# A change to a kernel

A Trainium2 kernel in raw Bass. Each change is traced through the code before it is run; then its result is given, and at the end why.

## The inputs

From the reference program:

~~~python
D_MODEL = 2048
BATCH = 1
SEQ = 256
DEPTH = 2
DEC_BATCH = 1
DEC_SEQ = 32
PAST_LEN = 256
CHUNK = 64
N_MIXERS = 2
N_LRU_LAYERS = (DEPTH + 1) // 2
N_POOL_LAYERS = DEPTH // 2
D_RNN = D_MODEL
LRU_HEADS = 8
LRU_BLOCK = D_RNN // LRU_HEADS
CONV_WIDTH = 4
LRU_C = 8.0
POOL_WINDOWS = (2, 4, 8, 16)
POOL_GROUPS = 4
POOL_GROUP_DIM = D_MODEL // POOL_GROUPS
POOL_STATE = max(POOL_WINDOWS) - 1
MOE_GROUPS = 4
MOE_EXPERTS_PER_GROUP = 4
N_EXPERTS = MOE_GROUPS * MOE_EXPERTS_PER_GROUP
MOE_TOP_K = 2
D_EXPERT = 512
DEEPNORM_ALPHA = (2.0 * DEPTH) ** 0.25
DEEPNORM_BETA = (8.0 * DEPTH) ** -0.25
LN_EPS = 1e-5
kernel_name = "hawk_pool_hmoe_stream_step"
F32 = jnp.float32
~~~

The reference program's inputs, by name, type and shape:

~~~text
x_prompt: float32 [1, 256, 2048]
x_sample: float32 [1, 32, 2048]
state_lru_h: float32 [1, 1, 2048]
state_lru_conv: float32 [1, 1, 3, 2048]
state_pool: float32 [1, 1, 15, 2048]
lru_w_in: float32 [1, 2048, 4096]
lru_conv_w: float32 [1, 4, 2048]
lru_conv_b: float32 [1, 2048]
lru_w_a: float32 [1, 8, 256, 256]
lru_b_a: float32 [1, 8, 256]
lru_w_x: float32 [1, 8, 256, 256]
lru_b_x: float32 [1, 8, 256]
lru_lambda: float32 [1, 2048]
lru_w_out: float32 [1, 2048, 2048]
pool_w: float32 [1, 4, 512, 512]
pool_scale: float32 [1, 2048]
ln_g: float32 [2, 2, 2048]
ln_b: float32 [2, 2, 2048]
moe_router_g_w: float32 [2, 2048, 4]
moe_router_g_b: float32 [2, 4]
moe_router_e_w: float32 [2, 2048, 16]
moe_router_e_b: float32 [2, 16]
moe_w_gate_up: float32 [2, 16, 2048, 1024]
moe_w_down: float32 [2, 16, 512, 2048]
~~~

## The kernel

This version passes the check below. Parts that the changes do not touch are left out, as marked.

~~~python
import numpy as np
import concourse.bass as bass
# ... lines 3 to 8 stand in the diff
AX = mybir.AxisListType
D = 2048
KD = D // 128
TP, TS = 256, 32
T = TP + TS
TILES = [(0, 128), (128, 128), (256, 32)]
HEADS = 8
CW = 4
TG = TP + TS + CW - 1
SEAM = TP + CW - 2
UX = TG + CW - 1
NG, NE = 4, 4
FE = 512
KF = FE // 128
W = 96
MORE = T // (W + 1)
PW = 15
ALPHA = 4.0 ** 0.25
EPS = 1e-5
NSLOT, SLOT = 6, 4096
SLOT0 = 4
C_OUT = 3 * HEADS
# ... lines 31 to 41 stand in the diff
def dmas_of(n):
    return 2 if n < C_OUT and n % 3 == 2 else 1
def ready_at(n):
# ... lines 45 to 50 stand in the diff
    def start(self, i, per):
        self.i, self.per, self.n = i, per, 0
    def __call__(self, ins):
        self.n += 1
        ins.then_inc(self.sem, 1)
# ... lines 56 to 58 left out
def encoder_step(nc, A, O):
    ctx = ExitStack()
    with ctx:
        def sb(name, shape, dt=F32):
            return ctx.enter_context(nc.sbuf_tensor(name, shape, dt))
        def sem(name):
# ... lines 65 to 73 stand in the diff
        ident = sb("ident", [128, 128])
        ones = sb("ones", [128, 128])
        onesd = sb("onesd", [128, 128])
        before = sb("before", [128, 128])
        iota_i = sb("iota_i", [128, 128], I32)
# ... lines 79 to 85 stand in the diff
        half_bx = sb("half_bx", [128, KD])
# ... lines 87 to 100 left out
        gate4 = sb("gate4", [128, 3, 4])
# ... lines 102 to 110 left out
        slotno = sb("slotno", [128, 3, 1])
        route_f = sb("route_f", [128, 8])
        route_i = sb("route_i", [1, 2, 8], I32)
        ps = ctx.enter_context(nc.psum_tensor("ps", [128, 8, 512], F32))
        def carve(tensor, at, *shape):
            n = int(np.prod(shape))
            v = tensor[:, at:at + n]
# ... lines 118 to 148 stand in the diff
        lam_exp = sem("lam_exp")
        vself = sem("vself")
        tr_full = [sem(f"tr_full{i}") for i in range(4)]
# ... lines 152 to 164 left out
        var_ready = [sem(f"var_ready{i}") for i in range(4)]
# ... lines 166 to 172 stand in the diff
        ex_out = [sem(f"ex_out{i}") for i in two]
# ... lines 174 to 187 stand in the diff
        cst_done, cstT_full, cstT_ready = sem("cst_done"), sem("cstT_full"), sem("cstT_ready")
        pst_full, pst_copied = sem("pst_full"), sem("pst_copied")
        pext_ready, pool_diff = sem("pext_ready"), sem("pool_diff")
        out_st, out_y = sem("out_st"), sem("out_y")
# ... lines 192 to 198 left out
        def ring_at(n):
            return ring[:, slot_of(n), :]
        block = ctx.enter_context(nc.Block())
        @block.sync
        def _(eng):
# ... lines 204 to 207 left out
            def lru_head(h, hh, it):
                for j in range(3):
# ... lines 210 to 219 left out
                    else:
                        if it is not None:
                            need = eng.snap(it * 6 + (n - NSLOT + 1))
                            eng.wait_ge(chunks_done, need)
                        for a, w in enumerate((w_a, w_x)):
                            src = w[bass.ds(h * (256 * 256), 256 * 256)]\
                                .rearrange("(k p j) -> p k j", k=2, p=128)
                            eng.dma_start(dst[:, a * 512:(a + 1) * 512].rearrange("p (k j) -> p k j", k=2), src)\
                               .then_inc(ring_ready[slot_of(n)], 16)
# ... lines 229 to 234 left out
            for i in range(N_OUT):
                n = C_OUT + i
                eng.wait_ge(chunks_done, n - NSLOT + 1)
                eng.dma_start(ring_at(n).rearrange("p (k c) -> p k c", c=256), w_out[:, :, i * 256:(i + 1) * 256])\
# ... lines 239 to 250 stand in the diff
                        n += 1
            extra = 0
            for l, base in enumerate((C_MOE0, C_MOE1)):
# ... lines 254 to 261 stand in the diff
                    window_loads(l, eng.snap(w + 0), eng.snap(w + extra), base)
                eng.wait_ge(route_ready[l], 1)
                n_win = eng.value_load(route_i[0:1, l, 0:1], min_val=NG, max_val=NG + MORE)
                with eng.If(n_win > NG):
                    with eng.Fori(NG, n_win) as w:
# ... lines 267 to 270 left out
                if l == 0:
                    extra = eng.snap(n_win - NG)
# ... lines 273 to 279 left out
        def _(eng):
            eng.memset(ident[:, :], 0.0).then_inc(consts, 1)
            eng.memset(before[:, :], 1.0).then_inc(consts, 1)
            eng.memset(ones[:, :], 1.0).then_inc(consts, 1)
            eng.memset(onesd[:, :], 1.0 / D).then_inc(consts, 1)
            eng.wait_ge(consts, 4)
            eng.affine_select(out=ident[:, :], in_=ident[:, :], compare_op=ALU.not_equal, fill=1.0, base=0,
                              pattern=[[-1, 128]], channel_multiplier=1).then_inc(consts, 1)
# ... lines 288 to 299 stand in the diff
            rows(V_CW, A["lru_conv_w"].rearrange("l w (b p) -> (l w b) p", p=128))
            rows(V_CB, A["lru_conv_b"].rearrange("l (b p) -> (l b) p", p=128))
# ... lines 302 to 304 left out
            rows(V_LNG, A["ln_g"].rearrange("l j (b p) -> (l j b) p", p=128))
            rows(V_LNB, A["ln_b"].rearrange("l j (b p) -> (l j b) p", p=128))
# ... lines 307 to 320 stand in the diff
                        continue
                    i, q = n // 4, n % 4
                    t0, m = TILES[i]
                    eng.wait_ge(tr_full[which], n + 1)
# ... lines 325 to 327 left out
                    else:
# ... lines 329 to 344 stand in the diff
            eng.activation(mark[0:1, 31:32], tiny[0:1, 0:1], ACT.Copy).then_inc(ri_read, 1)
            with eng.Fori(0, HEADS // 2) as it:
                for hh in range(2):
                    h = it * 2 + hh
                    eng.wait_ge(chunks_done, it * 6 + (3 * hh + 1))
# ... lines 350 to 354 left out
                    eng.wait_ge(chunks_done, it * 6 + (3 * hh + 2))
                    eng.wait_ge(head_done, it * 2 + (hh + 1))
                    eng.activation(GS[:, :, 0:T], ps[:, 2:4, 0:T], ACT.Square).then_inc(gsq_ready, 1)
# ... lines 358 to 395 left out
            def moe(l):
# ... lines 397 to 402 left out
                if l == 0:
                    eng.wait_ge(cstT_full, 1)
                    eng.activation(cstT[:, :], ps[:, 2, 0:128], ACT.Copy).then_inc(cstT_ready, 1)
# ... lines 406 to 408 left out
                    for j, o in enumerate(dst):
                        eng.dma_start(o.rearrange("(b p) -> b p", p=128), cstT[j:128:8, :]).then_inc(out_st, 16)
# ... lines 411 to 432 stand in the diff
                if l == 0:
                    act_extra.append(eng.snap(n_win - NG))
            act_extra = []
# ... lines 436 to 449 stand in the diff
            layer_norm(3, 3)
            evacuate_x(3, False, range(12))
            eng.wait_ge(out_st, 160)
        @block.tensor
# ... lines 454 to 464 stand in the diff
                    t0, m = TILES[i]
                    if to_feature and q == 0:
                        eng.wait_ge(x_in[i], 16)
                    if n >= 4 and which in (0, 3):
                        eng.wait_ge((tr_act if n % 2 == 0 else tr_dve)[which], (n - 4) // 2 + 1)
                    elif n >= 4:
                        eng.wait_ge(tr_act[which], n - 3)
                    for b in range(4):
                        k = 4 * q + b
                        if to_feature:
                            last = nc.tensor.transpose(ps[:, 4 + n % 4, b * 128:b * 128 + m],
                                                       xtok[0:m, i, k * 128:(k + 1) * 128], ident[0:m, 0:m])
                        else:
# ... lines 478 to 495 stand in the diff
            with eng.Fori(0, HEADS // 2) as it:
                for hh in range(2):
                    for j in range(2):
                        n = 3 * hh + j
                        eng.wait_ge(ring_ready[slot_of(n)], it * (16 * dmas_of(n)) + ready_at(n))
                        if j == 1:
                            eng.wait_ge(gelu_done, it * 2 + (hh + 1))
                        wv = ring_at(n).rearrange("p (k c) -> p k c", c=256)
# ... lines 504 to 522 left out
            for i in range(N_OUT):
                n = C_OUT + i
                eng.wait_ge(ring_ready[slot_of(n)], ready_at(n))
                if i >= 3:
                    eng.wait_ge(z_ready[0], 2 * (i - 2))
                wv = ring_at(n).rearrange("p (k c) -> p k c", c=256)
                for b in range(2):
                    for k in range(KD):
                        last = mm(ps[:, (2 * i + b) % 6, 0:T], wv[:, k, b * 128:(b + 1) * 128], yT[:, k, :],
                                  start=(k == 0), stop=(k == KD - 1))
                last.then_inc(chunks_done, 1)
            def layer_norm(n):
                for k in range(KD):
                    eng.wait_ge(sq_ready[n], k + 1)
                    mm(ps[:, 6, 0:T], onesd[:, :], sq[:, k % 2, :], start=(k == 0), stop=(k == KD - 1))\
                        .then_inc(sq_used[n], 1)
# ... lines 539 to 544 stand in the diff
                    for k in range(KD):
                        if i == 0:
                            eng.wait_ge(x_ready[2 * l], k + 1)
                        last = mm(o, xT[:, k, t0:t0 + m], wrT[:, l, :, k], start=False, stop=(k == KD - 1))
                last.then_inc(lg_done[l], 1)
# ... lines 550 to 555 left out
                for j in range(3):
                    last = mm(ps[:, 1, 16:20], ones[:, :], Gh[:, j, :], start=(j == 0), stop=(j == 2))
                last.then_inc(cnt_done[l], 1)
                transpose_x(1 + l, False, range(4, 12))
                if l == 0:
                    eng.wait_ge(cst_done, 1)
# ... lines 562 to 632 stand in the diff
                    pe_extra.append(eng.snap(n_win - NG))
            pe_extra = []
            layer_norm(0)
# ... lines 636 to 649 stand in the diff
                eng.wait_ge(pool_diff, g + 1)
                eng.wait_ge(ring_ready[slot_of(n)], pe_extra[0] * 64 + ready_at(n))
                wv = ring_at(n)[:, 0:2048].rearrange("p (k j) -> p k j", k=4)
                if g >= 1:
                    eng.wait_ge(z_ready[2], 4 * g)
                for b in range(4):
                    for k in range(4):
# ... lines 657 to 663 stand in the diff
            eng.wait_ge(x_ready[3], KD)
            transpose_x(3, False)
        @block.vector
        def _(eng):
            V = nc.vector
            link = SelfOrder(eng, vself)
            TS_, TT_, STT = V.tensor_scalar, V.tensor_tensor, V.scalar_tensor_tensor
# ... lines 671 to 685 left out
            def signal(s, n=1):
                marks.append(0)
                c = len(marks)
                V.memset(mark[0:1, c:c + 1], 0.0).then_inc(s, n)
# ... lines 690 to 701 left out
            signal(gelu_done, 1)
# ... lines 703 to 712 stand in the diff
            TS_(half_bx[:, :], prmT[:, V_BX * KD:(V_BX + 1) * KD], 0.5, None, ALU.mult)
# ... lines 714 to 803 left out
            def moe(l):
# ... lines 805 to 868 left out
                for x in range(MORE):
                    link(TS_(t4[:, :], mbase[:, :], float(x), None, ALU.is_le))
                    link(TT_(t4[:, :], t4[:, :], gidx[:, :], ALU.mult))
# ... lines 872 to 914 stand in the diff
                eng.wait_ge(zall[1 + 2 * l], 1)
# ... lines 916 to 924 stand in the diff
                    STT(z[:, k, :], ps[:, b, 0:T], prmT[:, c:c + 1], z[:, k, :], ALU.mult, ALU.add)\
# ... lines 926 to 931 left out
            eng.wait_ge(x_ready[1], KD)
            Ls = PW + TP
            for g in range(NG):
                win = 2 << g
# ... lines 936 to 942 stand in the diff
# ... lines 943 to 946 left out
                    src = dst
# ... lines 948 to 966 left out
_INS = ["x_prompt", "x_sample", "state_lru_h", "state_lru_conv", "state_pool", "lru_w_in", "lru_conv_w", "lru_conv_b",
        "lru_w_a", "lru_b_a", "lru_w_x", "lru_b_x", "lru_lambda", "lru_w_out", "pool_w", "pool_scale", "ln_g", "ln_b",
        "moe_router_g_w", "moe_router_g_b", "moe_router_e_w", "moe_router_e_b", "moe_w_gate_up", "moe_w_down"]
_OUTS = [("y_prompt", (1, TP, D)), ("y_sample", (1, TS, D)), ("lru_h_prompt", (1, 1, D)),
# ... lines 971 to 977 left out
    A = {name: nc.dram_tensor(f"in_{name}", arrays[f"in_{name}"].shape, F32, kind="ExternalInput").ap() for name in _INS}
    O = {name: nc.dram_tensor(f"out_{name}", shape, F32, kind="ExternalOutput").ap() for name, shape in _OUTS}
# ... lines 980 to 982 left out
~~~

## The check

Each version is built for the chip and then run in the instruction-level simulator with its race detector on. The run must end, and the outputs must be finite and agree with the reference within bounds. A version can fail by a data race, a semaphore race, a deadlock, NaN or inf, wrong values, a read of memory that it has not written, or a refusal by the build. The simulator fills memory that was never written with NaN and refuses most reads of bytes that still belong to an earlier tile. The race detector takes semaphore waits and drains, with what follows from them, as order. Queue order serves between TensorE's matmuls and transposes, except in the row-tile case below; on another engine it does not order a compute instruction's write after an earlier compute instruction's read, whatever the distance. It also counts as data races, when nothing orders them, two engines on one PSUM bank and 32-partition quadrant, reads included; two matmuls from different row tiles of one tiling mode into one bank and quadrant; and two Pool instructions in which different Q7 cores both read or both write the same 16 partitions, the cores being counted from each operand's start partition. A wait on an engine's compute instruction covers its earlier compute instructions. Most reads of SBUF or PSUM bytes last written under another tensor's name are refused, padding included.

## Change 1, to the kernel above

~~~diff
--- before.py
+++ after.py
@@ -3,6 +3,7 @@
 from concourse import mybir
 from contextlib import ExitStack
 F32 = mybir.dt.float32
+F32R = mybir.dt.float32r
 I32 = mybir.dt.int32
 ALU = mybir.AluOpType
 ACT = mybir.ActivationFunctionType
@@ -31,11 +32,19 @@
 N_OUT = 8
 C_MOE0 = C_OUT + N_OUT
 PER_WIN = 24
+DN_WIN = 8
 C_POOL = C_MOE0 + NG * PER_WIN
 C_MOE1 = C_POOL + NG
-GU_DONE = [4, 8, 14, 20]
-DN_DONE = [10, 16, 22, 24]
+DONE_MOE0 = C_MOE0
+DONE_POOL = DONE_MOE0 + NG * DN_WIN
+DONE_MOE1 = DONE_POOL + NG
+NPART, PART = 4, 512
+PARTS_CHUNK = SLOT // PART
+PARTS_GU = 4 * PARTS_CHUNK
+PARTS_WIN = NE * PARTS_GU
 WINDOW_ORDER = [("gu", 0), ("gu", 1), ("dn", 0), ("gu", 2), ("dn", 1), ("gu", 3), ("dn", 2), ("dn", 3)]
+KINDS = [kind for kind, e in WINDOW_ORDER for _ in range(4 if kind == "gu" else 2)]
+WINDOW_POS = {we: sum(4 if k == "gu" else 2 for k, _ in WINDOW_ORDER[:i]) for i, we in enumerate(WINDOW_ORDER)}
 V_CW, V_CB, V_BA, V_BX, V_LAM, V_LNG, V_LNB, V_SCALE, V_H0, V_CONV0 = 0, 4, 5, 6, 7, 8, 12, 16, 17, 18
 def slot_of(n):
     return (n + SLOT0) % NSLOT
@@ -45,6 +54,7 @@
     return 16 * sum(dmas_of(m) for m in range(n % NSLOT, n + 1, NSLOT))
 LRU_LINKS = 28
 MOE_LINKS = 5
+CREDIT = 16
 class SelfOrder:
     def __init__(self, eng, sem):
         self.eng, self.sem, self.n, self.i, self.per = eng, sem, 0, None, 0
@@ -65,9 +75,9 @@
             return ctx.enter_context(nc.semaphore(name))
         ring = sb("ring", [128, NSLOT, SLOT])
         xT = sb("xT", [128, KD, T])
-        z = sb("z", [128, KD, T])
+        z = xT
         xtok = sb("xtok", [128, 3, D])
-        arena = sb("arena", [128, 7616])
+        arena = sb("arena", [128, 4096])
         prmT = sb("prmT", [128, 24 * KD])
         wrT = sb("wrT", [128, 2, 20, KD])
         brow = sb("brow", [1, 2, 20])
@@ -79,7 +89,7 @@
         iota_f = sb("iota_f", [128, 128])
         valid = sb("valid", [128, 3, 1])
         rcount = sb("rcount", [128, 16])
-        poolpre = sb("poolpre", [128, KD, PW])
+        poolpre = sb("poolpre", [128, PW, KD])
         cst = sb("cst", [128, KD, 8])
         cstT = sb("cstT", [128, 128])
         half_ba = sb("half_ba", [128, KD])
@@ -118,31 +128,35 @@
             names = " ".join("abc"[:len(shape)])
             kw = {"abc"[i]: s for i, s in enumerate(shape[1:], 1)}
             return v.rearrange(f"p ({names}) -> p {names}", **kw) if len(shape) > 1 else v
-        xg = carve(arena, 0, KD, W)
-        osb = carve(arena, 1536, D)
-        act = [carve(arena, 3584 + 384 * i, KF, W) for i in range(2)]
-        th = carve(arena, 4352, KF * W)
-        P = carve(arena, 5120, 3, W)
-        S = carve(arena, 5408, T)
-        gbc = carve(arena, 5696, NE, W)
-        grep = arena[:, 6080:7616].rearrange("p (i e c) -> p i e c", i=3, e=NE)
+        whi = sb("whi", [128, NPART, PART], F32R)
+        wlo = sb("wlo", [128, NPART, PART], F32R)
+        xhi = sb("xhi", [128, KD, W], F32R)
+        xlo = sb("xlo", [128, KD, W], F32R)
+        osb = carve(arena, 0, D)
+        act = [carve(arena, 2048 + 384 * i, KF, W) for i in range(2)]
+        th = carve(arena, 2816, FE)
+        P = carve(arena, 3328, 3, W)
+        S = carve(arena, 3616, T)
+        gslot = carve(arena, 3904, NE)
         prow = carve(sq[:, :, :].rearrange("p a t -> p (a t)"), 0, 3, 128)
-        wrow = [(arena[0:16, l * 2560:l * 2560 + 512].rearrange("k (p g) -> k p g", g=4),
-                 arena[0:16, l * 2560 + 512:(l + 1) * 2560].rearrange("k (p g) -> k p g", g=16)) for l in range(2)]
-        pstrow = arena[0:PW, 5120:5120 + D]
-        prow_out = arena[0:PW, 0:2 * D].rearrange("r (s d) -> r s d", s=2)
-        zf = z[:, :, :].rearrange("p k t -> p (k t)")
-        UC, GG, GS, TR, TX, AA, TL = [carve(zf, i * 2 * TG, 2, TG) for i in range(7)]
+        xTf = xT[:, :, :].rearrange("p k t -> p (k t)")
+        wbase = [arena, xTf]
+        wrow = [(b[0:16, 0:512].rearrange("k (p g) -> k p g", g=4),
+                 b[0:16, 512:2560].rearrange("k (p g) -> k p g", g=16)) for b in wbase]
+        pstrow = arena[0:120, 2560:2816].rearrange("r (a p) -> r a p", a=2)
+        prow_out = arena[0:2 * PW, 0:D]
+        UC, GG, GS, TR, TX, AA, TL = [carve(arena, i * 2 * TG, 2, TG) for i in range(7)]
         xtf = xtok[:, :, :].rearrange("p i d -> p (i d)")
         yT = carve(xtf, 0, KD, T)
         PX = PW + TP + PW + TS
         pext, pa, pb = [carve(xtf, i * 4 * PX, 4, PX) for i in range(3)]
         pdiff = [carve(xtf, 12 * PX + i * 4 * T, 4, T) for i in range(2)]
         x_in = [sem(f"x_in{i}") for i in range(3)]
-        prm_in, wr_in, pst_in = sem("prm_in"), sem("wr_in"), sem("pst_in")
+        prm_in, wr_in, pst_in, brow_in = sem("prm_in"), sem("wr_in"), sem("pst_in"), sem("brow_in")
         consts = sem("consts")
         ring_ready = [sem(f"ring_ready{i}") for i in range(NSLOT)]
         chunks_done = sem("chunks_done")
+        hi_ready, lo_ready, parts_used = sem("hi_ready"), sem("lo_ready"), sem("parts_used")
         init_tr = sem("init_tr")
         init_cp = sem("init_cp")
         derived = sem("derived")
@@ -166,7 +180,7 @@
         std_ready = [sem(f"std_ready{i}") for i in range(4)]
         norm_q = [sem(f"norm_q{i}") for i in range(4)]
         x_ready = [sem(f"x_ready{i}") for i in range(4)]
-        ax_ready = [sem(f"ax_ready{i}") for i in range(3)]
+        ax_ready = [sem(f"ax_ready{i}") for i in range(2)]
         two = range(2)
         lg_done = [sem(f"lg_done{i}") for i in two]
         ex_in = [sem(f"ex_in{i}") for i in two]
@@ -174,14 +188,13 @@
         oh_ready = [sem(f"oh_ready{i}") for i in two]
         cnt_done = [sem(f"cnt_done{i}") for i in two]
         route_ready = [sem(f"route_ready{i}") for i in two]
-        grep_ready = [sem(f"grep_ready{i}") for i in two]
         P_ready = [sem(f"P_ready{i}") for i in two]
         aux_full = [sem(f"aux_full{i}") for i in two]
         aux_act = [sem(f"aux_act{i}") for i in two]
         aux_dve = [sem(f"aux_dve{i}") for i in two]
         th_ready = [sem(f"th_ready{i}") for i in two]
-        gu_free = [sem(f"gu_free{i}") for i in two]
-        act_ready = [sem(f"act_ready{i}") for i in two]
+        gated = [sem(f"gated{i}") for i in two]
+        xhi_ready = [sem(f"xhi_ready{i}") for i in two]
         o_act = [sem(f"o_act{i}") for i in two]
         o_dve = [sem(f"o_dve{i}") for i in two]
         vmoe = [sem(f"vmoe{i}") for i in two]
@@ -239,12 +252,22 @@
                    .then_inc(ring_ready[slot_of(n)], 16)
             def window_loads(l, group, seq, base):
                 n = base
+                done = DONE_MOE0 if l == 0 else DONE_MOE1
                 for kind, e in WINDOW_ORDER:
                     for c in range(4 if kind == "gu" else 2):
                         w, per_expert, k = (gu_w[l], D * 2 * FE, 4) if kind == "gu" else (dn_w[l], FE * D, 2)
                         at = eng.snap(group * (NE * per_expert) + (e * per_expert + c * 128 * SLOT))
-                        need = eng.snap(seq * PER_WIN + (n - NSLOT + 1))
-                        eng.wait_ge(chunks_done, need)
+                        p = n - base
+                        last = (p - NSLOT) % PER_WIN
+                        before_w = 0 if p >= NSLOT else 1
+                        upto = KINDS[:last + 1]
+                        dn_need = eng.snap(seq * DN_WIN + (done + upto.count("dn") - before_w * DN_WIN))
+                        lo_need = eng.snap(seq * PARTS_WIN + (l * NG * PARTS_WIN + CREDIT + PARTS_CHUNK *
+                                           (upto.count("gu") - before_w * KINDS.count("gu"))))
+                        if KINDS[last] == "dn" or before_w:
+                            eng.wait_ge(chunks_done, dn_need)
+                        if KINDS[last] == "gu":
+                            eng.wait_ge(lo_ready, lo_need)
                         src = w[bass.ds(at, 128 * SLOT)].rearrange("(k p f) -> p k f", k=k, p=128)
                         dst = ring_at(n).rearrange("p (k f) -> p k f", k=k)
                         eng.dma_start(dst, src).then_inc(ring_ready[slot_of(n)], 16)
@@ -254,8 +277,12 @@
                 if l == 1:
                     for g in range(NG):
                         n = C_POOL + g
-                        need = eng.snap(extra * PER_WIN + (n - NSLOT + 1))
-                        eng.wait_ge(chunks_done, need)
+                        if g < 2:
+                            lo_need = eng.snap(extra * PARTS_WIN + (CREDIT + NG * PARTS_WIN - (1 - g) * PARTS_CHUNK))
+                            eng.wait_ge(lo_ready, lo_need)
+                        else:
+                            need = eng.snap(extra * DN_WIN + (DONE_POOL - 4 + (g - 1)))
+                            eng.wait_ge(chunks_done, need)
                         eng.dma_start(ring_at(n)[:, 0:2048].rearrange("p (k j) -> p k j", k=4), pool_w[g])\
                            .then_inc(ring_ready[slot_of(n)], 16)
                 with eng.Fori(0, NG) as w:
@@ -288,12 +315,20 @@
             eng.affine_select(out=before[:, :], in_=before[:, :], compare_op=ALU.is_gt, fill=0.0, base=0,
                               pattern=[[1, 128]], channel_multiplier=-1).then_inc(consts, 1)
             eng.iota(iota_i[:, :], pattern=[[1, 128]], base=0, channel_multiplier=0).then_inc(consts, 1)
-            for n in range(3):
+            for l in two:
+                eng.wait_ge(tr_full[1 + l], 12)
                 for k in range(KD):
-                    eng.wait_ge(x_ready[n], k + 1)
-                    eng.tensor_scalar(z[:, k, :], xT[:, k, :], ALPHA, None, ALU.mult).then_inc(ax_ready[n], 1)
+                    eng.tensor_scalar(xT[:, k, :], xT[:, k, :], ALPHA, None, ALU.mult).then_inc(ax_ready[l], 1)
         @block.scalar
         def _(eng):
+            for l in two:
+                eng.dma_start(wbase[l][0:16, 0:512],
+                              A["moe_router_g_w"][l].rearrange("(k p) g -> k (p g)", p=128)).then_inc(wr_in, 16)
+                eng.dma_start(wbase[l][0:16, 512:2560],
+                              A["moe_router_e_w"][l].rearrange("(k p) g -> k (p g)", p=128)).then_inc(wr_in, 16)
+            prows = A["state_pool"][0, 0].rearrange("r (k p) -> (r k) p", p=128)
+            for a in range(2):
+                eng.dma_start(pstrow[:, a, :], prows[a * 120:(a + 1) * 120, :]).then_inc(pst_in, 16)
             def rows(v, src):
                 r0, q = (v % 8) * KD, v // 8
                 eng.dma_start(prow[r0:r0 + src.shape[0], q, :], src).then_inc(prm_in, 16)
@@ -307,14 +342,6 @@
             rows(V_SCALE, A["pool_scale"].rearrange("l (b p) -> (l b) p", p=128))
             rows(V_H0, A["state_lru_h"].rearrange("l n (b p) -> (l n b) p", p=128))
             rows(V_CONV0, A["state_lru_conv"].rearrange("l n w (b p) -> (l n w b) p", p=128))
-            for l in two:
-                eng.dma_start(arena[0:16, l * 2560:l * 2560 + 512],
-                              A["moe_router_g_w"][l].rearrange("(k p) g -> k (p g)", p=128)).then_inc(wr_in, 16)
-                eng.dma_start(arena[0:16, l * 2560 + 512:(l + 1) * 2560],
-                              A["moe_router_e_w"][l].rearrange("(k p) g -> k (p g)", p=128)).then_inc(wr_in, 16)
-                eng.dma_start(brow[0:1, l, 0:4], A["moe_router_g_b"][l:l + 1, :]).then_inc(wr_in, 16)
-                eng.dma_start(brow[0:1, l, 4:20], A["moe_router_e_b"][l:l + 1, :]).then_inc(wr_in, 16)
-            eng.dma_start(pstrow, A["state_pool"][0, 0]).then_inc(pst_in, 16)
             def evacuate_x(which, to_feature, part):
                 for n in part:
                     if n % 2 and which in (0, 3):
@@ -329,16 +356,19 @@
                         o = xtok[0:m, i, q * 512:(q + 1) * 512]
                         s = ps[0:m, 4 + n % 4, :]
                     eng.activation(o, s, ACT.Copy).then_inc(tr_act[which], 1)
-            eng.wait_ge(init_tr, 1)
+            for l in two:
+                eng.dma_start(brow[0:1, l, 0:4], A["moe_router_g_b"][l:l + 1, :]).then_inc(brow_in, 16)
+                eng.dma_start(brow[0:1, l, 4:20], A["moe_router_e_b"][l:l + 1, :]).then_inc(brow_in, 16)
+            for l in two:
+                eng.wait_ge(init_tr, 1 + l)
+                eng.activation(wrT[:, l, :, :].rearrange("p j k -> p (j k)"), ps[:, 1 + l, 0:320], ACT.Copy)\
+                   .then_inc(init_cp, 1)
+            eng.wait_ge(init_tr, 3)
+            eng.activation(poolpre[:, :, :].rearrange("p r k -> p (r k)"), ps[:, 3, 0:KD * PW], ACT.Copy)\
+               .then_inc(init_cp, 1)
+            eng.wait_ge(init_tr, 4)
             eng.activation(prmT[:, 0:336], ps[:, 0, 0:336], ACT.Copy).then_inc(init_cp, 1)
             evacuate_x(0, True, range(12))
-            for l in two:
-                eng.wait_ge(init_tr, 2 + l)
-                eng.activation(wrT[:, l, :, :].rearrange("p j k -> p (j k)"), ps[:, 1 + l, 0:320], ACT.Copy)\
-                   .then_inc(init_cp, 1)
-            eng.wait_ge(init_tr, 4)
-            eng.activation(poolpre[:, :, :].rearrange("p k r -> p (k r)"), ps[:, 3, 0:KD * PW], ACT.Copy)\
-               .then_inc(init_cp, 1)
             eng.wait_ge(derived, 1)
             eng.activation(sp[1][:, :], sp[0][:, :], ACT.Exp, scale=-1.0).then_inc(lam_exp, 1)
             eng.activation(mark[0:1, 30:31], tiny[0:1, 0:1], ACT.Copy).then_inc(u_copied, 2)
@@ -411,22 +441,40 @@
                 eng.wait_ge(route_ready[l], 1)
                 n_win = eng.value_load(route_i[0:1, l, 0:1], min_val=NG, max_val=NG + MORE)
                 base = C_MOE0 if l == 0 else C_MOE1
+                done = DONE_MOE0 if l == 0 else DONE_MOE1
                 with eng.Fori(0, n_win) as w:
                     seq = w if l == 0 else w + act_extra[0]
-                    eng.wait_ge(aux_full[l], w * 22 + 1)
+                    def high_parts(e, part):
+                        n0 = base + WINDOW_POS["gu", e]
+                        for q in part:
+                            n, at = n0 + q // PARTS_CHUNK, q % PARTS_CHUNK
+                            if at == 0:
+                                eng.wait_ge(ring_ready[slot_of(n)], seq * 64 + ready_at(n))
+                            eng.wait_ge(parts_used, seq * PARTS_WIN + ((l * NG + 0) * PARTS_WIN + e * PARTS_GU + q + 1))
+                            eng.activation(whi[:, q % NPART, :], ring_at(n)[:, at * PART:(at + 1) * PART], ACT.Copy)\
+                               .then_inc(hi_ready, 1)
+                    def transposed(e):
+                        eng.wait_ge(aux_full[l], w * 26 + (7 + e))
+                        eng.activation(act[e % 2][:, :, :].rearrange("p f w -> p (f w)"), ps[:, 6 + e % 2, 0:KF * W],
+                                       ACT.Copy).then_inc(aux_act[l], 1)
+                    high_parts(0, range(NPART))
+                    eng.wait_ge(aux_full[l], w * 26 + 1)
                     eng.activation(S[0:W, :], ps[0:W, 6, 0:T], ACT.Copy).then_inc(aux_act[l], 1)
-                    eng.wait_ge(aux_full[l], w * 22 + 2)
-                    eng.activation(gbc[:, :, :], ps[:, 7, 0:NE * W].rearrange("p (e w) -> p e w", e=NE), ACT.Copy,
-                                   scale=0.5).then_inc(aux_act[l], 1)
+                    eng.wait_ge(aux_full[l], w * 26 + 2)
+                    eng.activation(gslot[0:W, :], ps[0:W, 7, 0:NE], ACT.Copy, scale=0.5).then_inc(aux_act[l], 1)
                     for q in range(4):
-                        eng.wait_ge(aux_full[l], w * 22 + (3 + q))
-                        eng.activation(xg[:, 4 * q:4 * q + 4, :],
+                        eng.wait_ge(aux_full[l], w * 26 + (3 + q))
+                        eng.activation(xhi[:, 4 * q:4 * q + 4, :],
                                        ps[:, 6 + q % 2, 0:4 * W].rearrange("p (k w) -> p k w", k=4), ACT.Copy)\
-                           .then_inc(aux_act[l], 1)
+                           .then_inc(xhi_ready[l], 1)
                     for e in range(NE):
-                        eng.wait_ge(chunks_done, seq * PER_WIN + (base + GU_DONE[e]))
-                        eng.activation(th[:, :], ps[:, 0, 0:KF * W], ACT.Tanh, scale=0.5).then_inc(th_ready[l], 1)
-                    eng.wait_ge(chunks_done, seq * PER_WIN + (base + DN_DONE[3]))
+                        high_parts(e, range(NPART if e == 0 else 0, PARTS_GU))
+                        if e >= 1:
+                            transposed(e - 1)
+                        eng.wait_ge(parts_used, seq * PARTS_WIN + (l * NG * PARTS_WIN + NPART + (e + 1) * PARTS_GU))
+                        eng.activation(th[0:W, :], ps[0:W, 0, :], ACT.Tanh, scale=0.5).then_inc(th_ready[l], 1)
+                    transposed(3)
+                    eng.wait_ge(chunks_done, seq * DN_WIN + (done + DN_WIN))
                     for b in range(2):
                         last = eng.activation(osb[0:W, b * 512:(b + 1) * 512], ps[0:W, 2 + b, :], ACT.Copy)
                     last.then_inc(o_act[l], 1)
@@ -436,14 +484,13 @@
             layer_norm(0, 0)
             moe(0)
             layer_norm(1, 1)
-            for n in range(8):
-                s, q = n // 4, n % 4
-                eng.wait_ge(pst_full, n + 1)
-                eng.activation(prow_out[:, s, q * 512:(q + 1) * 512], ps[0:PW, 4 + n % 4, :], ACT.Copy)\
+            for q in range(4):
+                eng.wait_ge(pst_full, q + 1)
+                eng.activation(prow_out[:, q * 512:(q + 1) * 512], ps[0:2 * PW, 4 + q, :], ACT.Copy)\
                    .then_inc(pst_copied, 1)
-            eng.wait_ge(pst_copied, 8)
-            eng.dma_start(O["pool_prompt"][0, 0], prow_out[:, 0, :]).then_inc(out_st, 16)
-            eng.dma_start(O["pool_sample"][0, 0], prow_out[:, 1, :]).then_inc(out_st, 16)
+            eng.wait_ge(pst_copied, 4)
+            eng.dma_start(O["pool_prompt"][0, 0], prow_out[0:PW, :]).then_inc(out_st, 16)
+            eng.dma_start(O["pool_sample"][0, 0], prow_out[PW:2 * PW, :]).then_inc(out_st, 16)
             layer_norm(2, 2)
             eng.wait_ge(out_st, 160)
             moe(1)
@@ -454,11 +501,6 @@
         def _(eng):
             mm = nc.tensor.matmul
             eng.wait_ge(consts, 7)
-            eng.wait_ge(prm_in, 160)
-            for q in range(3):
-                r = 128 if q < 2 else 80
-                last = nc.tensor.transpose(ps[:, 0, q * 128:q * 128 + r], prow[0:r, q, :], ident[0:r, 0:r])
-            last.then_inc(init_tr, 1)
             def transpose_x(which, to_feature, part=range(12)):
                 for n in part:
                     i, q = n // 4, n % 4
@@ -478,18 +520,22 @@
                             last = nc.tensor.transpose(ps[0:m, 4 + n % 4, b * 128:(b + 1) * 128],
                                                        xT[:, k, t0:t0 + m], ident[:, :])
                     last.then_inc(tr_full[which], 1)
-            transpose_x(0, True)
-            eng.wait_ge(wr_in, 128)
+            eng.wait_ge(wr_in, 64)
             for l in two:
                 for j in range(20):
                     src = wrow[l][0][:, :, j] if j < 4 else wrow[l][1][:, :, j - 4]
                     last = nc.tensor.transpose(ps[:, 1 + l, j * 16:(j + 1) * 16], src, ident[0:16, 0:16])
                 last.then_inc(init_tr, 1)
-            eng.wait_ge(pst_in, 16)
-            for k in range(KD):
-                last = nc.tensor.transpose(ps[:, 3, k * PW:(k + 1) * PW], pstrow[:, k * 128:(k + 1) * 128],
-                                           ident[0:PW, 0:PW])
+            eng.wait_ge(pst_in, 32)
+            for a in range(2):
+                last = nc.tensor.transpose(ps[:, 3, a * 120:(a + 1) * 120], pstrow[:, a, :], ident[0:120, 0:120])
             last.then_inc(init_tr, 1)
+            eng.wait_ge(prm_in, 160)
+            for q in range(3):
+                r = 128 if q < 2 else 80
+                last = nc.tensor.transpose(ps[:, 0, q * 128:q * 128 + r], prow[0:r, q, :], ident[0:r, 0:r])
+            last.then_inc(init_tr, 1)
+            transpose_x(0, True)
             eng.wait_ge(tr_act[0], 6)
             eng.wait_ge(tr_dve[0], 6)
             eng.wait_ge(init_cp, 4)
@@ -539,6 +585,8 @@
                 eng.wait_ge(zsum_ready[n], 1)
                 mm(ps[:, 7, 0:T], onesd[:, :], zsum[:, :], start=True, stop=True).then_inc(stat_done[n], 1)
             def moe(l):
+                if l == 0:
+                    eng.wait_ge(brow_in, 64)
                 for i, (t0, m) in enumerate(TILES):
                     o = ps[0:m, 0, i * 32:i * 32 + 20]
                     mm(o, ones[0:1, 0:m], brow[0:1, l, :], start=True, stop=False)
@@ -562,71 +610,90 @@
                     nc.tensor.transpose(ps[:, 2, 0:128], cst[:, :, :].rearrange("p b j -> p (b j)"), ident[:, :])\
                         .then_inc(cstT_full, 1)
                 base = C_MOE0 if l == 0 else C_MOE1
-                eng.wait_ge(grep_ready[l], 1)
                 eng.wait_ge(tr_act[1 + l], 12)
                 eng.wait_ge(route_ready[l], 1)
                 n_win = eng.value_load(route_i[0:1, l, 0:1], min_val=NG, max_val=NG + MORE)
                 with eng.Fori(0, n_win) as w:
                     seq = w if l == 0 else w + pe_extra[0]
+                    def gate_up(e, chunks):
+                        if chunks[0] == 0:
+                            eng.wait_ge(gated[l], w * 4 + (e + 1))
+                        for c in chunks:
+                            if e == 0:
+                                eng.wait_ge(aux_dve[l], w * 20 + (3 + c))
+                            for q in range(c * PARTS_CHUNK, (c + 1) * PARTS_CHUNK):
+                                k, half, buf = q // 2, q % 2, q % NPART
+                                eng.wait_ge(lo_ready, seq * PARTS_WIN + (l * NG * PARTS_WIN + CREDIT + e * PARTS_GU + q + 1))
+                                o = ps[0:W, half, :]
+                                mm(o, xhi[:, k, :], whi[:, buf, :], start=(k == 0), stop=False)
+                                mm(o, xlo[:, k, :], whi[:, buf, :], start=False, stop=False)
+                                mm(o, xhi[:, k, :], wlo[:, buf, :], start=False, stop=(k == KD - 1))\
+                                    .then_inc(parts_used, 1)
+                    def transpose_act(e):
+                        eng.wait_ge(gated[l], w * 4 + (e + 2))
+                        if e < 2:
+                            eng.wait_ge(aux_dve[l], w * 20 + (5 + e))
+                        else:
+                            eng.wait_ge(aux_act[l], w * 6 + (1 + e))
+                        for f in range(KF):
+                            last = nc.tensor.transpose(ps[:, 6 + e % 2, f * W:(f + 1) * W],
+                                                       th[0:W, f * 128:(f + 1) * 128], ident[0:W, 0:W])
+                        last.then_inc(aux_full[l], 1)
+                    def down(e, chunks):
+                        if chunks[0] == 0:
+                            eng.wait_ge(aux_act[l], w * 6 + (3 + e))
+                            if e == 0:
+                                eng.wait_ge(o_act[l], w + 1)
+                                eng.wait_ge(o_dve[l], w + 1)
+                        for c in chunks:
+                            n = base + WINDOW_POS["dn", e] + c
+                            eng.wait_ge(ring_ready[slot_of(n)], seq * 64 + ready_at(n))
+                            wv = ring_at(n).rearrange("p (k f) -> p k f", k=2)
+                            for kk in range(2):
+                                for j in range(4):
+                                    last = mm(ps[0:W, 2 + j, :], act[e % 2][:, 2 * c + kk, :],
+                                              wv[:, kk, j * 512:(j + 1) * 512],
+                                              start=(e == 0 and c == 0 and kk == 0),
+                                              stop=(e == 3 and c == 1 and kk == 1))
+                            last.then_inc(chunks_done, 1)
                     eng.wait_ge(P_ready[l], w + 1)
-                    eng.wait_ge(aux_dve[l], w * 16 + 1)
+                    eng.wait_ge(aux_dve[l], w * 20 + 1)
                     for i, (t0, m) in enumerate(TILES):
                         last = nc.tensor.transpose(ps[0:W, 6, t0:t0 + m], P[0:m, i, :], ident[0:m, 0:m])
                     last.then_inc(aux_full[l], 1)
-                    eng.wait_ge(aux_dve[l], w * 16 + 2)
-                    for e in range(NE):
-                        for i in range(3):
-                            last = mm(ps[:, 7, e * W:(e + 1) * W], grep[:, i, e, :], P[:, i, :],
-                                      start=(i == 0), stop=(i == 2))
+                    eng.wait_ge(aux_dve[l], w * 20 + 2)
+                    for i in range(3):
+                        last = mm(ps[0:W, 7, 0:NE], P[:, i, :], gate4[:, i, :], start=(i == 0), stop=(i == 2))
                     last.then_inc(aux_full[l], 1)
                     for q in range(4):
-                        eng.wait_ge(aux_act[l], w * 6 + (1 + q))
+                        if q < 2:
+                            eng.wait_ge(aux_act[l], w * 6 + (1 + q))
+                        else:
+                            eng.wait_ge(aux_dve[l], w * 20 + (1 + q))
                         for b in range(4):
                             k = 4 * q + b
                             for i in range(3):
                                 last = mm(ps[:, 6 + q % 2, b * W:(b + 1) * W], xtok[:, i, k * 128:(k + 1) * 128],
                                           P[:, i, :], start=(i == 0), stop=(i == 2))
                         last.then_inc(aux_full[l], 1)
-                    n = base
-                    for kind, e in WINDOW_ORDER:
-                        if kind == "gu":
-                            eng.wait_ge(gu_free[l], w * 4 + (e + 1))
-                            for c in range(4):
-                                if e == 0:
-                                    eng.wait_ge(aux_act[l], w * 6 + (3 + c))
-                                eng.wait_ge(ring_ready[slot_of(n)], seq * 64 + ready_at(n))
-                                wv = ring_at(n).rearrange("p (k f) -> p k f", k=4)
-                                for f in range(8):
-                                    for kk in range(4):
-                                        last = mm(ps[:, f // 4, (f % 4) * W:(f % 4 + 1) * W],
-                                                  wv[:, kk, f * 128:(f + 1) * 128], xg[:, 4 * c + kk, :],
-                                                  start=(c == 0 and kk == 0 and f % 4 == 0),
-                                                  stop=(c == 3 and kk == 3), skip_group_check=True)
-                                last.then_inc(chunks_done, 1)
-                                n += 1
-                        else:
-                            eng.wait_ge(act_ready[l], w * 4 + (e + 1))
-                            if e == 0:
-                                eng.wait_ge(o_act[l], w + 1)
-                                eng.wait_ge(o_dve[l], w + 1)
-                            for c in range(2):
-                                eng.wait_ge(ring_ready[slot_of(n)], seq * 64 + ready_at(n))
-                                wv = ring_at(n).rearrange("p (k f) -> p k f", k=2)
-                                for kk in range(2):
-                                    for j in range(4):
-                                        last = mm(ps[0:W, 2 + j, :], act[e % 2][:, 2 * c + kk, :],
-                                                  wv[:, kk, j * 512:(j + 1) * 512],
-                                                  start=(e == 0 and c == 0 and kk == 0),
-                                                  stop=(e == 3 and c == 1 and kk == 1))
-                                last.then_inc(chunks_done, 1)
-                                n += 1
+                    gate_up(0, range(4))
+                    for e in range(3):
+                        gate_up(e + 1, range(3))
+                        transpose_act(e)
+                        gate_up(e + 1, range(3, 4))
+                        if e < 2:
+                            down(e, range(2))
+                    down(2, range(1))
+                    transpose_act(3)
+                    down(2, range(1, 2))
+                    down(3, range(2))
                     eng.wait_ge(o_act[l], w + 2)
                     eng.wait_ge(o_dve[l], w + 2)
                     for j in range(KD):
                         if j < 2:
                             eng.wait_ge(aux_act[l], w * 6 + (5 + j))
                         else:
-                            eng.wait_ge(aux_dve[l], w * 16 + (j + 1))
+                            eng.wait_ge(aux_dve[l], w * 20 + (5 + j))
                         mm(ps[:, 6 + j % 2, 0:T], osb[0:W, j * 128:(j + 1) * 128], S[0:W, :], start=True, stop=True)\
                             .then_inc(aux_full[l], 1)
                 if l == 0:
@@ -636,14 +703,10 @@
             moe(0)
             layer_norm(1)
             eng.wait_ge(x_ready[1], KD)
-            for n in range(8):
-                s, q = n // 4, n % 4
-                t0 = (TP if s == 0 else T) - PW
-                if n >= 4:
-                    eng.wait_ge(pst_copied, n - 3)
+            for q in range(4):
                 for b in range(4):
-                    last = nc.tensor.transpose(ps[0:PW, 4 + n % 4, b * 128:(b + 1) * 128],
-                                               xT[:, 4 * q + b, t0:t0 + PW], ident[:, :])
+                    src = xT[:, 4 * q + b, :].rearrange("p (n t) -> p n t", t=TS)[:, T // TS - 2:, TS - PW:]
+                    last = nc.tensor.transpose(ps[0:2 * PW, 4 + q, b * 128:(b + 1) * 128], src, ident[:, :])
                 last.then_inc(pst_full, 1)
             for g in range(NG):
                 n = C_POOL + g
@@ -657,7 +720,7 @@
                         last = mm(ps[:, b, 0:T], wv[:, k, b * 128:(b + 1) * 128], pdiff[g % 2][:, k, :],
                                   start=(k == 0), stop=(k == 3))
                 last.then_inc(chunks_done, 1)
-            eng.wait_ge(pst_copied, 8)
+            eng.wait_ge(pst_copied, 4)
             layer_norm(2)
             moe(1)
             layer_norm(3)
@@ -703,10 +766,12 @@
             signal(head_done, 1)
             for l in two:
                 signal(aux_dve[l], 2)
-                signal(gu_free[l], 1)
+                signal(gated[l], 1)
                 signal(o_act[l], 1)
                 signal(o_dve[l], 1)
-            eng.wait_ge(init_cp, 1)
+            signal(lo_ready, CREDIT)
+            signal(parts_used, NPART)
+            eng.wait_ge(init_cp, 4)
             lam = prmT[:, V_LAM * KD:(V_LAM + 1) * KD]
             STT(sp[0][:, :], lam, -1.0, lam, ALU.mult, ALU.max).then_inc(derived, 1)
             TS_(half_ba[:, :], prmT[:, V_BA * KD:(V_BA + 1) * KD], 0.5, None, ALU.mult)
@@ -872,43 +937,49 @@
                     link(STT(t4[:, :], more[:, :], float(x), t4[:, :], ALU.is_gt, ALU.mult))
                     link(V.tensor_reduce(route_f[:, 1 + x:2 + x], t4[:, :], AX.X, ALU.add))
                 V.tensor_copy(route_i[0:1, l, :], route_f[0:1, :]).then_inc(route_ready[l], 1)
-                for i in range(3):
-                    for e in range(NE):
-                        ins = TS_(grep[:, i, e, :], ones[:, :], gate4[:, i, e:e + 1], None, ALU.mult)
-                ins.then_inc(grep_ready[l], 1)
-                eng.wait_ge(ax_ready[2 * l], KD)
+                def one_hot():
+                    for i in range(3):
+                        ins = TS_(P[:, i, :], iota_f[:, 0:W], slotno[:, i, :], None, ALU.is_equal)
+                    return ins.then_inc(P_ready[l], 1)
+                one_hot()
+                eng.wait_ge(ax_ready[l], KD)
                 eng.wait_ge(route_ready[l], 1)
                 n_win = eng.value_load(route_i[0:1, l, 0:1], min_val=NG, max_val=NG + MORE)
                 base = C_MOE0 if l == 0 else C_MOE1
+                done = DONE_MOE0 if l == 0 else DONE_MOE1
                 with eng.Fori(0, n_win) as w:
                     seq = w if l == 0 else w + dve_extra[0]
                     lk = SelfOrder(eng, vmoe[l])
                     lk.start(w, MOE_LINKS)
-                    eng.wait_ge(chunks_done, seq * PER_WIN + (base - PER_WIN + 1))
-                    for i in range(3):
-                        ins = TS_(P[:, i, :], iota_f[:, 0:W], slotno[:, i, :], None, ALU.is_equal)
-                    ins.then_inc(P_ready[l], 1)
-                    eng.wait_ge(P_ready[l], w + 1)
-                    lk(TS_(slotno[:, :, :], slotno[:, :, :], -float(W), None, ALU.add))
+                    def low_parts(e, part):
+                        n0 = base + WINDOW_POS["gu", e]
+                        for q in part:
+                            n, at = n0 + q // PARTS_CHUNK, q % PARTS_CHUNK
+                            eng.wait_ge(hi_ready, seq * PARTS_WIN + (l * NG * PARTS_WIN + e * PARTS_GU + q + 1))
+                            TT_(wlo[:, q % NPART, :], ring_at(n)[:, at * PART:(at + 1) * PART],
+                                whi[:, q % NPART, :].bitcast(F32), ALU.subtract).then_inc(lo_ready, 1)
+                    low_parts(0, range(NPART))
+                    for q in range(4):
+                        eng.wait_ge(xhi_ready[l], w * 4 + (q + 1))
+                        TT_(xlo[:, 4 * q:4 * q + 4, :], ps[:, 6 + q % 2, 0:4 * W].rearrange("p (k w) -> p k w", k=4),
+                            xhi[:, 4 * q:4 * q + 4, :].bitcast(F32), ALU.subtract).then_inc(aux_dve[l], 1)
                     for e in range(NE):
+                        low_parts(e, range(NPART if e == 0 else 0, PARTS_GU))
                         eng.wait_ge(th_ready[l], w * 4 + (e + 1))
-                        prev = DN_DONE[e - 2] if e >= 2 else DN_DONE[e + 2] - PER_WIN
-                        eng.wait_ge(chunks_done, seq * PER_WIN + (base + prev))
-                        a = act[e % 2]
-                        af = a.rearrange("p f w -> p (f w)")
-                        lk(STT(af, th[:, :], 1.0, ps[:, 0, 0:KF * W], ALU.add, ALU.mult))
-                        TT_(af, af, ps[:, 1, 0:KF * W], ALU.mult).then_inc(gu_free[l], 1)
-                        eng.wait_ge(gu_free[l], w * 4 + (e + 2))
+                        lk(STT(th[0:W, :], th[0:W, :], 1.0, ps[0:W, 0, :], ALU.add, ALU.mult))
                         if e == 0:
                             eng.wait_ge(aux_act[l], w * 6 + 2)
-                        TT_(a, a,
-                            gbc[:, e, :].unsqueeze(1).to_broadcast([128, KF, W]), ALU.mult).then_inc(act_ready[l], 1)
-                    eng.wait_ge(chunks_done, seq * PER_WIN + (base + DN_DONE[3]))
+                        STT(th[0:W, :], th[0:W, :], gslot[0:W, e:e + 1], ps[0:W, 1, :], ALU.mult, ALU.mult)\
+                            .then_inc(gated[l], 1)
+                    lk(TS_(slotno[:, :, :], slotno[:, :, :], -float(W), None, ALU.add))
+                    one_hot()
+                    eng.wait_ge(P_ready[l], w + 2)
+                    eng.wait_ge(chunks_done, seq * DN_WIN + (done + DN_WIN))
                     for b in range(2, 4):
                         ins = V.tensor_copy(osb[0:W, b * 512:(b + 1) * 512], ps[0:W, 2 + b, :])
                     ins.then_inc(o_dve[l], 1)
                     for j in range(KD):
-                        eng.wait_ge(aux_full[l], w * 22 + (7 + j))
+                        eng.wait_ge(aux_full[l], w * 26 + (11 + j))
                         TT_(z[:, j, :], z[:, j, :], ps[:, 6 + j % 2, 0:T], ALU.add).then_inc(aux_dve[l], 1)
                     lk.check()
                 signal(zall[1 + 2 * l], 1)
@@ -916,9 +987,8 @@
                 if l == 0:
                     dve_extra.append(eng.snap(n_win - NG))
             def pool_add(g, extra):
-                if g == 0:
-                    eng.wait_ge(ax_ready[1], KD)
-                eng.wait_ge(chunks_done, extra * PER_WIN + (C_POOL + g + 1))
+                link(TS_(z[:, 4 * g:4 * g + 4, :], xT[:, 4 * g:4 * g + 4, :], ALPHA, None, ALU.mult))
+                eng.wait_ge(chunks_done, extra * DN_WIN + (DONE_POOL + g + 1))
                 for b in range(4):
                     k = 4 * g + b
                     c = V_SCALE * KD + k
@@ -936,7 +1006,7 @@
                 blk = slice(4 * g, 4 * g + 4)
                 V.memset(pext[:, :, 0:PW], 0.0)
                 V.tensor_copy(pext[:, :, PW:Ls], xT[:, blk, 0:TP])
-                V.tensor_copy(pext[:, :, Ls:Ls + PW], poolpre[:, blk, :])
+                V.tensor_copy(pext[:, :, Ls:Ls + PW], poolpre[:, :, blk].rearrange("p r k -> p k r"))
                 link(V.tensor_copy(pext[:, :, Ls + PW:PX], xT[:, blk, TP:T]))
                 src = pext
                 for j in range(g + 1):
~~~

### Trace

**Step 1, hunks in order.**
- Constants: F32R, DN_WIN=8, DONE_*, NPART=4, PART=512, PARTS_WIN=128, KINDS, WINDOW_POS, CREDIT=16.
- Buffers: `z = xT`; arena shrinks from 7616 to 4096; poolpre becomes [PW, KD]; new whi, wlo, xhi, xlo; UC..TL move into arena; wrow[1] moves into xT; pstrow has 120 rows; prow_out has 30.
- Semaphores: hi_ready, lo_ready, parts_used, brow_in, gated and xhi_ready are new; ax_ready drops to 2; grep_ready, gu_free and act_ready go.
- Sync: ring waits are split between chunks_done and lo_ready; pool loads likewise.
- Pool: scales xT in place after tr_full[1+l].
- Scalar: the order of initial loads and copies; the MoE window makes whi, xhi, gslot, tanh and act; pool state takes four copies.
- TensorE: initial transposes reordered, router bias wait, split matmuls, act transposes, four groups of pool-state transposes.
- Vector: credits, init_cp 4, wlo/xlo, gating, one_hot at the window's end, `pool_add` scales in place, poolpre view.

**Step 2, ring waits.** KINDS is gu×8, dn×2, gu×4, dn×2, gu×4, dn×4. Layer 0, window 0, p=0: last=18, dn_need=32+4-8=28, lo_need=16-8=8. The previous tenant is n=26, needing 27, so 28 suffices. At p=1, n=27 needs 28 and gets it; at p=5, last=23 gives 32 for n=31. In window 1, p=0: lo_need=136=16+120, which is 15 gate/up chunks, and position 18 is the fifteenth. Layer 1 without extras: p=2 gives 68+5-8=65, pool chunk 0 done. Pool loads g=0,1 wait lo_ready 520 and 528 (positions 18, 19); g=2,3 wait 61 and 62, which are dn2's chunks. A lo part follows its hi part through hi_ready, so ScalarE's ring read is covered too.

**Step 3, part pipeline.** ScalarE waits parts_used ≥ t+1 for part t, with credit 4, so buffer t%4 is rewritten only after t-4 was consumed. Vector waits hi_ready t+1; TensorE waits lo_ready 16+t+1. Part 31 of expert 1 needs parts 0..27 consumed. TensorE reaches chunk 3 after `transpose_act(0)`, which needs gated=2 and aux_dve=5, neither of which waits for high_parts(1). No cycle forms there. `down(0)` then waits aux_act=3, issued after high_parts(1). Both credits come from Vector before any TensorE increment that could meet the same waits, since the latter follow lo_ready.

**Step 4, banks 6 and 7 and counts.** aux_full per window: 1+1+4+4+16=26. `transposed(e)` waits 7+e, and scatter waits 11+j. aux_dve: 4+16=20 with credit 2; gather q=2 waits 3 (xlo 0 done), act transpose e=0 waits 5 (xlo 2 done), scatter j=2 waits 7 (scatter 0 added). In window 1, `w * 20 + 1`=21 means j=14 has been read, and 22 means j=15. aux_act is 6 per window; e=2 waits 3, scatter j=0 waits 5. Each engine pair on one bank is ordered.

**Step 5, banks 0 and 1, th, act.** Tanh waits 4+(e+1)·32; `gate_up(e+1)` waits gated e+2. th is overwritten after `transposed(e-1)`, so its TensorE reads are complete. act[0] is rewritten at `transposed(2)`, after transpose 2 on TensorE, behind `down(0)`. Links: 4+1=5=MOE_LINKS. The product is 0.5·gate·(1+tanh(g/2))·g·up, as intended.

**Step 6, operands and space.** The chunk row is k×1024, so part q holds k=q//2, half=q%2. Each output is 512 fp32 columns, one bank. xlo takes one PSUM input, as the Trainium skill's PSUM page allows. Removed storage is 18432+14080 bytes per partition; added is 16384+12288, so the total falls. UC..TL need 7·582=4074 of 4096.

**Step 7, initial aliases.** wrow[1] occupies xT[0:16]; TensorE reads it before `transpose_x(0, True)`, and every xT evacuation waits tr_full[0] or init_tr. pstrow at 2560..2816 clears wrow[0]. poolpre columns are r·16+k, matching the new view. Four initial copies precede init_cp 4.

**Step 8, in-place scaling in MoE.** Does Pool overwrite xT while TensorE reads it? `eng.wait_ge(tr_full[1 + l], 12)` follows the router matmuls and all 12 groups of transposes, so these reads are covered. Scatter adds wait ax_ready KD. Layer norm code is left out; element-for-element in-place use raises nothing in the printed lines.

**Step 9, in-place scaling in the pool layer.** Who still reads xT when `link(TS_(z[:, 4 * g:4 * g + 4, :], xT[:, 4 * g:4 * g + 4, :], ALPHA, None, ALU.mult))` writes it? The printed lines show two readers.
- Vector's own pext copies: the last one is linked, and that wait covers the earlier ones.
- TensorE's pool-state transposes: `src = xT[:, 4 * q + b, :]...`, issued after x_ready[1] and signalling only pst_full.

For g=0 the transposes of q=0 read blocks 0..3, tokens 241..255 and 273..287, exactly bytes the TS_ writes. Vector also passes x_ready[1], builds pext and pdiff, signals pool_diff, and enters `pool_add(0)`. The TS_ stands before `eng.wait_ge(chunks_done, extra * DN_WIN + (DONE_POOL + g + 1))`, so that wait orders nothing for it. pool_diff runs from Vector to TensorE, the wrong direction. pst_full is awaited by ScalarE, and no printed Vector line waits for pst_full or pst_copied. The removed ax_ready wait would not help either.

Could an unseen line hold a wait? Lines 943-966 are partly left out. A chunks_done wait there before pool_add(0) would need the changed window units, and the diff alters none there. TensorE's chunk 1 waits z_ready[2] ≥ 4, so pool_add(0) must run before chunk 1. In the old code xT was not written during the pool layer until layer_norm(2), so no such wait was needed.

For g≥1, pool_add(0)'s chunks_done wait already covers all four groups of transposes. Only g=0 is exposed.

**Step 10, remaining places.** The token view (n t), t=32, [7:9], [17:32] gives the right 30 tokens. prow_out's DMAs are awaited by out_st 160 before moe(1) writes osb; P at 3328 is clear of it. Whether `transpose` accepts a source with free shape [2, 15] the Trainium skill does not say.

**Step 11, weighing.** Counts, banks, ring and space hold. The exposed write is Vector's first scaling of xT blocks 0..3 against TensorE's pool-state reads, with no semaphore path from the transposes to it. Timing would probably leave values right, but between these two engines the detector takes only waits and drains, with what follows from them, as order. The forecast is a data race, with an unseen wait before `pool_add(0)` as the main chance of a pass.

Verdict before the run: it fails with a data race (chance of passing: 25 in 100).

### Result

The version was refused by the build.

~~~text
AssertionError: matmul: the stationary operand (lhsT) lowers to [[4608, 128], [32, 2], [1, 15]], which must be a [K, M] pattern with exactly one free dimension (got 3 dims including the partition dim); slice or rearrange lhsT so its free dims merge (the compiler back end: "RHS AP can only have one free dimension")
  line 1050, in kernel: encoder_step(nc, A, O)
  line 500, in encoder_step: @block.tensor
  line 709, in _: last = nc.tensor.transpose(ps[0:2 * PW, 4 + q, b * 128:(b + 1) * 128], src, ident[:, :])
~~~

## Trying a fix

The build refuses the pool-state transpose. Its source, change 1's `src`, views the 288 tokens as 9 rows of 32, then takes 2 rows and 15 columns. That gives [[4608, 128], [32, 2], [1, 15]]: 4608 is KD * T, and two free dims remain because a step of 32 cannot merge with a run of 15. Outside the DoubleRow modes, a stationary operand may have one. Step 10 left this open. The two runs, 241..255 and 273..287, lie inside one run 241..287 of TS + PW = 47 tokens. Transposing it puts the prompt rows at 0..14 and the sample rows at 32..46, so the copy and the DMAs must follow. Two transposes into adjacent rows would start an output at partition 15, which is no column tile. The other printed transposes have one free dim. Step 9's unordered scaling of blocks 0..3, which the refusal hid, needs a wait for pst_full 4.

~~~diff
--- before.py
+++ after.py
@@ -145,5 +145,5 @@
                  b[0:16, 512:2560].rearrange("k (p g) -> k p g", g=16)) for b in wbase]
         pstrow = arena[0:120, 2560:2816].rearrange("r (a p) -> r a p", a=2)
-        prow_out = arena[0:2 * PW, 0:D]
+        prow_out = arena[0:TS + PW, 0:D]
         UC, GG, GS, TR, TX, AA, TL = [carve(arena, i * 2 * TG, 2, TG) for i in range(7)]
         xtf = xtok[:, :, :].rearrange("p i d -> p (i d)")
@@ -487,9 +487,9 @@
             for q in range(4):
                 eng.wait_ge(pst_full, q + 1)
-                eng.activation(prow_out[:, q * 512:(q + 1) * 512], ps[0:2 * PW, 4 + q, :], ACT.Copy)\
+                eng.activation(prow_out[:, q * 512:(q + 1) * 512], ps[0:TS + PW, 4 + q, :], ACT.Copy)\
                    .then_inc(pst_copied, 1)
             eng.wait_ge(pst_copied, 4)
             eng.dma_start(O["pool_prompt"][0, 0], prow_out[0:PW, :]).then_inc(out_st, 16)
-            eng.dma_start(O["pool_sample"][0, 0], prow_out[PW:2 * PW, :]).then_inc(out_st, 16)
+            eng.dma_start(O["pool_sample"][0, 0], prow_out[TS:TS + PW, :]).then_inc(out_st, 16)
             layer_norm(2, 2)
             eng.wait_ge(out_st, 160)
@@ -706,6 +706,6 @@
             for q in range(4):
                 for b in range(4):
-                    src = xT[:, 4 * q + b, :].rearrange("p (n t) -> p n t", t=TS)[:, T // TS - 2:, TS - PW:]
-                    last = nc.tensor.transpose(ps[0:2 * PW, 4 + q, b * 128:(b + 1) * 128], src, ident[:, :])
+                    src = xT[:, 4 * q + b, TP - PW:T]
+                    last = nc.tensor.transpose(ps[0:TS + PW, 4 + q, b * 128:(b + 1) * 128], src, ident[:, :])
                 last.then_inc(pst_full, 1)
             for g in range(NG):
@@ -988,4 +988,6 @@
                     dve_extra.append(eng.snap(n_win - NG))
             def pool_add(g, extra):
+                if g == 0:
+                    eng.wait_ge(pst_full, 4)
                 link(TS_(z[:, 4 * g:4 * g + 4, :], xT[:, 4 * g:4 * g + 4, :], ALPHA, None, ALU.mult))
                 eng.wait_ge(chunks_done, extra * DN_WIN + (DONE_POOL + g + 1))
~~~

The source now has one free dim of 47, and the output starts at partition 0. All 47 rows are written before they are copied, within the arena rows that osb already uses, so space and counts stay. The new Vector wait orders the scaling after all transposes; those need only x_ready[1], which Vector has passed, so no cycle forms. The main risk is another fault, in the in-place layer norm or the left-out lines, that the refusal hid. Chance of passing: 66 in 100.

The patched version passed the check.

The run confirms that the 47-token operand builds and that the merged transposes deliver the right rows in simulation; the patched version was not run on a chip. The patch cures the build fault and keeps the merge, 16 transposes in four groups where there were 32 in eight, at the price of 17 middle rows copied and not sent out. No run tested the added wait alone. It asks slightly much: `pst_full` 1 would cover blocks 0..3, so overlap with the other three groups' transposes is given up.

## Why change 1 failed

The rule comes from the build's assertion: the stationary operand of TensorE, which is the source of a `transpose`, must, outside the DoubleRow modes, lower to a [K, M] pattern with exactly one free dimension once the free dims that can merge have merged. Before the change each transpose took `xT[:, 4 * q + b, t0:t0 + PW]`, one contiguous run of a row, and that protected these lines.

On a chip. The build refuses this version, so no program exists and nothing reaches a chip.

The trace in hindsight. Step 10 reached the deciding operand, named its free shape [2, 15], and left its legality open. The verdict then treated the line as accepted. Step 6, on operand legality, did not visit this transpose at all. The printed code gave the whole pattern: step 32, count 2, then step 1, count 15, which cannot merge. A new form of TensorE's stationary operand deserved to rank above a race that only a run can report, because a refusal by the build is met before any run.

Step 9's race was not tested by the first run, which ended in the build. No printed wait of the failing version orders the transposes before Vector's scaling, though some of Vector's lines before `pool_add(0)` are left out and could hold one. The patched version adds a wait for `pst_full` before the scaling of group 0. That the race would have been reported is likely, not run: the patched version carried both repairs at once. The byte counts of step 6 and the token ranges of step 10 recount correctly.

To carry over. When a change gives a matmul or a transpose a new stationary operand, as by merging several transposes through a strided slice, write out the [step, count] pairs of the operand passed as lhsT and check that, outside the DoubleRow modes, its free dimensions merge into one. An operand question left open belongs in the ranking ahead of faults that need a run.
